# A change to a kernel

A Trainium2 kernel in raw Bass. Each change is traced through the code before it is run; then its result is given, and at the end why.

## The inputs

From the reference program:

~~~python
D_MODEL = 1024
BATCH = 1
SEQ = 512
DEPTH = 1
RET_HEADS = 4
RET_DK = 128
RET_DV = 256
RET_CHUNK = 128
ROPE_BASE = 10000.0
ATT_PATTERNS = ((128, 1), (512, 4), (2048, 16))
ATT_GROUPS = 3
ATT_HEADS_PER_GROUP = 4
ATT_HEADS = ATT_GROUPS * ATT_HEADS_PER_GROUP
ATT_DH = 128
ATT_QBLOCK = 128
REL_BUCKETS = 32
REL_MAX_EXACT = REL_BUCKETS // 2
REL_MAX_DIST = 2048
N_EXPERTS = 32
TOP_K = 4
D_EXPERT = D_MODEL
SWIGLU_LIMIT = 7.0
SWIGLU_ALPHA = 1.702
MOE_BLOCK = 128
EPS = 1e-6
GN_EPS = 1e-5
RET_QK_W = RET_HEADS * RET_DK
RET_V_W = RET_HEADS * RET_DV
ATT_W = ATT_HEADS * ATT_DH
ATT_OUT_W = ATT_HEADS_PER_GROUP * ATT_DH
IN_SPLITS = (RET_QK_W, RET_QK_W, RET_V_W, RET_V_W, ATT_W, ATT_W, ATT_W, D_MODEL, D_MODEL)
IN_W = 9728
MIX_WIDTH = D_MODEL
DA_HEADS = 4
DA_QK_DIM = 64
DA_V_DIM = 2 * DA_QK_DIM
DA_WIDTH = DA_HEADS * DA_V_DIM
GLA_HEADS = 4
GLA_V_DIM = 64
GLA_K_DIM = GLA_V_DIM // 2
GLA_WIDTH = GLA_HEADS * GLA_V_DIM
GLA_GATE_RANK = 16
GLA_GATE_NORM = 16.0
def setup_inputs(seed=0):
    out = dict(first_inputs(seed))
    for name, value in second_inputs(seed + 1).items():
        if name != "x":
            out[name + "_2"] = value
    for name, value in third_inputs(seed + 2).items():
        if name != "x":
            out[name + "_3"] = value
    return out
def setup_inputs(seed=0):
    import zlib
    import numpy as np
    out = dict(_drawn_inputs(seed))
    spreads = {}
    factors = {'b_mlp1': 5.074,
     'b_mlp2': 5.02,
     'rwkv_k_k_3': 6.966,
     'rwkv_ln_w_3': 8.0,
     'rwkv_ln_b_3': 8.0,
     'norm_final_3': 2.692}
    for name, (base, spread) in spreads.items():
        noise = np.random.default_rng([zlib.crc32(name.encode()), seed]).standard_normal(out[name].shape)
        drawn = base * np.exp(spread * noise) if base else spread * noise
        out[name] = jnp.asarray(drawn.astype(out[name].dtype))
    for name, factor in factors.items():
        out[name] = (out[name] * factor).astype(out[name].dtype)
    return out
~~~

## The kernel

This version passes the check below. Parts that the changes do not touch are left out, as marked.

~~~python
import math
from contextlib import ExitStack
import numpy as np
import concourse.bass as bass
from concourse import mybir
F32 = mybir.dt.float32
F32R = mybir.dt.float32r
I32 = mybir.dt.int32
ALU = mybir.AluOpType
ACT = mybir.ActivationFunctionType
AX = mybir.AxisListType.X
P = 128
D = 1024
S = 512
NT = S // P
KD = D // P
RING = 6
SLOT = 2048
# ... lines 19 to 21 left out
EXPERTS = 32
TOPK = 4
CAP = 128
SPILLS = S * TOPK // CAP - 1
FFN = 2816
FFN_T = FFN // P
RWKV_C = 32
# ... lines 29 to 33 left out
        first, _ = self.span.get(stage, (n, n))
# ... lines 35 to 40 left out
    parts, at = [], 0
# ... lines 42 to 47 left out
def rows(w, k0, nk, c0, n=512):
    return [(n, 0, n, w[k0 * P:(k0 + nk) * P, c0:c0 + n].rearrange("(k p) n -> p k n", p=P))]
class Kit:
    def __init__(self, nc, ctx, A, out, stream):
        self.nc, self.ctx, self.A, self.out, self.stream, self.scoped = nc, ctx, A, out, stream, []
# ... lines 53 to 55 left out
        self.ident = self.sb(ctx, "identity", [P, P])
        self.ones = self.sb(ctx, "ones", [P, P])
        self.ps = ctx.enter_context(nc.psum_tensor("psum", [P, 8, 512], F32))
# ... lines 59 to 66 left out
        self.moe_gathered, self.moe_scattered = self.sem("moe_gathered"), self.sem("moe_scattered")
        self.x_source, self.x_loaded = A["x"][0].rearrange("(t p) d -> p t d", p=P), self.sem("x_loaded")
    def sb(self, ctx, name, shape, dt=F32):
        return ctx.enter_context(self.nc.sbuf_tensor(name, shape, dt))
    def sem(self, name):
        sem = self.ctx.enter_context(self.nc.semaphore(name))
# ... lines 73 to 85 left out
    def load(self, eng, dst, src, **kw):
        eng.dma_start(dst, src, **kw).then_inc(self.loads, 16)
        self.loads_n += 16
# ... lines 89 to 99 left out
    def slot(self, n, width=512):
        return self.ring[:, n % RING, :].rearrange("p (k n) -> p k n", n=width)
    def issue(self, sp, n):
        for width, at, cols, src in self.stream.chunks[n]:
# ... lines 104 to 113 left out
    def use_T(self, pe, n, width, tile, src, out, last, m=P, sub=slice(None), nk=KD):
# ... lines 115 to 121 left out
def linear(K, stage, kind, src, per_unit, act=None, dve=None, act_runs_ahead=2):
    nc = K.nc
    first, last = K.stream.span[stage]
# ... lines 125 to 133 left out
    with nc.Block() as block:
# ... lines 135 to 138 left out
        def _(pe):
            for j in range(units):
# ... lines 141 to 143 left out
                k0 = 0
# ... lines 145 to 182 left out
class SplitWeights:
    def __init__(self, K, ctx, stage):
        self.K, self.nc = K, K.nc
        self.first, self.last = K.stream.span[stage]
        self.w = K.sb(ctx, f"{stage}_w", [P, 2, 2, HALF], F32R)
        self.rounded, self.split = K.sem(f"{stage}_rounded"), K.sem(f"{stage}_split")
# ... lines 189 to 200 left out
    def views(self, n, place):
        width = self.K.stream.chunks[n][0][0]
        r0, nr, _ = [h for h in self.halves[n] if h[2] == place][0]
        high, low = (self.w[:, place, part, 0:nr * width] for part in range(2))
        return self.K.ring[:, n % RING, r0 * width:(r0 + nr) * width], high, low
    def act_high(self, sc, n, place):
        raw, high, _ = self.views(n, place)
# ... lines 208 to 210 left out
    def pool(self, po):
        for n in range(self.first, self.last):
            for _, _, place in self.halves[n]:
                raw, high, low = self.views(n, place)
# ... lines 215 to 220 left out
    def used(self, ins, place):
        ins.then_inc(self.K.chunk_used if place else self.first_used, 1)
    def rows(self, out, x, w, r0, nr, opens, closes):
# ... lines 224 to 254 left out
def linear_split(K, stage, kind, src, per_unit, act=None, dve=None, act_runs_ahead=2, paired=True):
    nc = K.nc
    first, last = K.stream.span[stage]
# ... lines 258 to 266 left out
    with ExitStack() as ctx:
        W = SplitWeights(K, ctx, stage)
        rows_of = {}
        for j in range(units):
            at = 0
# ... lines 272 to 282 left out
        def split_source(eng, i):
            n, place = order[i]
            r, nr = rows_of[n, place]
            high = parts[:, place, 0, 0:nr, :]
# ... lines 287 to 358 left out
def load_columns(K, name, vectors, ctx):
    nc = K.nc
    at, r = {}, 0
    for key, v in vectors:
        at[key] = r
# ... lines 364 to 366 left out
    turned, copied = K.sem(f"{name}_turned"), K.sem(f"{name}_copied")
    with nc.sbuf_tensor(f"{name}_rows", [P, P], F32) as raw:
# ... lines 369 to 383 left out
def modulation(K, stage, c_cols, bias, gates, scale1, shift1, scale2, shift2, g1, g2):
    nc = K.nc
    first, last = K.stream.span[stage]
# ... lines 387 to 446 left out
def normalise(K, name, xn, scale, shift, dst):
    nc = K.nc
    squared, var, root, normed, turned = (K.sem(f"{name}_{s}") for s in ("squared", "var", "root", "normed", "turned"))
# ... lines 450 to 524 left out
def add_residual(K, stage, src, per_unit, gate=None):
# ... lines 526 to 570 left out
def retention(K, pair, retT):
    nc, A = K.nc, K.A
    first, _ = K.stream.span["ret"]
# ... lines 574 to 577 left out
    with ExitStack() as ctx:
# ... lines 579 to 591 left out
        ps = K.ps
        with nc.Block() as block:
# ... lines 594 to 643 left out
            def _(sc):
                W.act_high(sc, first, 0)
                W.act_high(sc, first, 1)
                for h in range(RH):
# ... lines 648 to 671 left out
                    nc.scalar.activation(retT[:, 2 * h:2 * h + 2, :], ps[:, 0:2, :], ACT.Copy).then_inc(out_done, 1)
# ... lines 673 to 766 left out
def dilated(K, pair, attT, T0, T12):
    nc = K.nc
    first, _ = K.stream.span["att"]
# ... lines 770 to 773 left out
    ps = K.ps
    with ExitStack() as ctx:
# ... lines 776 to 783 left out
        with nc.Block() as block:
# ... lines 785 to 788 left out
            def _(pe):
# ... lines 790 to 798 left out
                def turn_output(u):
# ... lines 800 to 802 left out
                    nc.tensor.transpose(ps[:, 7, 0:P], o[:, :], K.ident[:, :]).then_inc(o_turned, 1)
# ... lines 804 to 847 left out
            def _(sc):
# ... lines 849 to 851 left out
                def take_output(u):
                    sc.wait_ge(o_turned, u + 1)
                    nc.scalar.activation(attT[:, u // 4, u % 4::4], ps[:, 7, 0:P], ACT.Copy).then_inc(copied, 1)
                highs(first)
                for h in range(AH):
# ... lines 857 to 874 left out
                    for c in range(4):
# ... lines 876 to 882 left out
                        nc.scalar.activation(pT[:, :], ps[:, 4:6, :].rearrange("p a n -> p (a n)")[:, 0:6 * P],
                                             ACT.Copy).then_inc(p_ready, 1)
# ... lines 885 to 916 left out
def route(K, wr, br, posm, gate, gsplit, units, tokens, h_rows):
    nc = K.nc
    A = K.A
# ... lines 920 to 922 left out
    unit_e, unit_f, unit_at, unit_last = units
    h_bank = lambda t: K.ps[:, 4 + 2 * (t % 2):6 + 2 * (t % 2), :]
    E = EXPERTS
    with ExitStack() as ctx:
# ... lines 927 to 942 left out
        found = K.sb(ctx, "rt_found", [P, 2, SPILLS])
        with nc.Block() as block:
# ... lines 945 to 989 left out
            def _(ve):
# ... lines 991 to 1007 left out
                nc.vector.tensor_tensor(lg[:, :, :], lg[:, :, :], m8[:, :, 0:1].to_broadcast([P, NT, E]),
                                        ALU.subtract).then_inc(masked, 1)
# ... lines 1010 to 1048 left out
PER = 2 * 12
ROWS = S + P
class Experts:
    def __init__(self, K, bufs):
        self.K, self.nc, self.B = K, K.nc, bufs
# ... lines 1054 to 1063 stand in the diff
        self.y_stored, self.gathering, self.scattering = n_("y_stored"), n_("gathering"), n_("scattering")
        self.first = K.stream.span["moe"][0]
    def ring_slot(self, chunk):
        return (self.first + chunk) % RING
    def raw(self, j):
        return self.K.ring[:, self.ring_slot(j // 2), (j % 2) * HALF:(j % 2 + 1) * HALF]
    def act_high(self, sc, u, j):
        chunk = j // 2
        sc.wait_ge(self.landed[self.ring_slot(chunk)], u * 32 + 16 * (chunk // RING + 1))
        sc.wait_ge(self.used, u * PER + (j - HALVES + 1))
        self.nc.scalar.activation(self.B["high"][:, j % HALVES, :], self.raw(j), ACT.Copy).then_inc(self.high, 1)
    def act_first_high(self, sc, j):
# ... lines 1076 to 1082 stand in the diff
                .then_inc(self.low_dve, 1)
    def pool_low(self, po, u, j):
        po.wait_ge(self.high, u * PER + (j + 1))
        self.nc.gpsimd.tensor_tensor(self.B["low"][:, j % HALVES, :], self.raw(j),
# ... lines 1087 to 1096 stand in the diff
                part(eng, u, j)
            elif ahead:
                part(eng, u + 1, j - PER)
    def dve_pick(self, ve, v, first=False):
        nc, B = self.nc, self.B
# ... lines 1102 to 1132 stand in the diff
        flat = lambda part: B["xe"][:, part, :, :].rearrange("p k n -> p (k n)")
        self.nc.vector.tensor_tensor(flat(1), self.K.ps[:, 4:6, :].rearrange("p a n -> p (a n)"),
# ... lines 1135 to 1186 stand in the diff
        if not first:
            po.wait_ge(self.x_turned, v)
        po.sem_inc(self.gathering, 1)
# ... lines 1190 to 1212 stand in the diff
        self.nc.scalar.activation(self.B["xe"][:, 0, :, :].rearrange("p k n -> p (k n)"),
# ... lines 1214 to 1241 stand in the diff
        nc.tensor.matmul(out, B["eye"][:, :], B["slot_base"][:, :], start=True, stop=False)
        for t in range(NT):
            ins = nc.tensor.matmul(out, B["pick"][:, t, :], B["gcol"][:, t, :], start=False, stop=(t == NT - 1))
        ins.then_inc(self.placed, 1)
    def pe_x_turn(self, pe, v):
        pe.wait_ge(self.gathered, v * 16 + 16)
        for k in range(KD):
            ins = self.nc.tensor.transpose(self.K.ps[:, 4 + k // 4, (k % 4) * P:(k % 4 + 1) * P],
                                           self.B["xg"][:, k * P:(k + 1) * P], self.K.ident[:, :])
        ins.then_inc(self.x_turned, 1)
    def pe_unit(self, pe, u, ahead=True):
        nc, ps, B = self.nc, self.K.ps, self.B
        def turn(c):
# ... lines 1255 to 1267 stand in the diff
                                     start=(k0 + k + part == 0 and not started), stop=False)
            self.wait_low(pe, u, j)
            for k in range(2):
                ins = nc.tensor.matmul(out, lhs[:, 0, k0 + k, :], low[:, k, :], start=False, stop=(k0 + k == KD - 1))
            ins.then_inc(self.used, 1)
# ... lines 1273 to 1297 stand in the diff
    nc, A, ring = K.nc, K.A, K.stream
    first, last = ring.span["moe"]
    unit_e, unit_f, unit_at, unit_last = units
    h_rows, y_rows = rows
    assert last - first == RING and 12 % RING == 0 and PER % HALVES == 0 and PER % 6 == 0
    loads0 = K.loads_n
# ... lines 1304 to 1319 stand in the diff
        made, b1_high, b1_ready = K.sem("moe_made"), K.sem("moe_b1_high"), K.sem("moe_b1_ready")
        gate_turned, gate_copied, b2_ready = K.sem("moe_gate_turned"), K.sem("moe_gate_copied"), K.sem("moe_b2_ready")
        bias_done, y_started = K.sem("moe_bias_done"), K.sem("moe_y_started")
        pair = lambda t: K.ps[:, 6 * ((t + 1) % 2):6 * ((t + 1) % 2) + 2, :]
        with nc.Block() as block:
# ... lines 1325 to 1336 stand in the diff
                n1 = sp.value_load(unit_last[0:1, 0:1], min_val=EXPERTS - 1, max_val=EXPERTS + SPILLS - 1)
                for t in range(NT):
                    sp.wait_ge(y_started, t + 1)
                    sp.dma_start(y_rows[t * P:(t + 1) * P, :], K.x[:, t, :]).then_inc(X.y_stored, 16)
                sp.dma_start(y_rows[S:S + P, :], K.x[:, 0, :]).then_inc(X.y_stored, 16)
                with sp.Fori(0, n1) as u:
                    e = sp.value_load(unit_e[0:1, bass.ds(u, 1)], min_val=0, max_val=EXPERTS - 1)
                    for chunk in range(RING):
                        refill(u, e, chunk)
                    e = sp.value_load(unit_e[0:1, bass.ds(u + 1, 1)], min_val=0, max_val=EXPERTS - 1)
                    for chunk in range(RING, 12):
                        refill(u, e, chunk)
                e = sp.value_load(unit_e[0:1, bass.ds(n1, 1)], min_val=0, max_val=EXPERTS - 1)
# ... lines 1350 to 1355 stand in the diff
                K.load(sp, K.x[:, :, :], y_rows[0:S, :].rearrange("(t p) d -> p t d", p=P))
                sp.wait_ge(K.loads, K.loads_n)
            @block.vector
# ... lines 1359 to 1380 stand in the diff
                for j in range(HALVES):
                    X.dve_low(ve, 0, j)
                for t in range(NT):
                    ve.wait_ge(bias_done, t + 1)
# ... lines 1385 to 1388 left out
                with ve.Fori(0, n1) as u:
                    X.dve_unit(ve, u)
                X.dve_unit(ve, n1, ahead=False)
            @block.gpsimd
# ... lines 1393 to 1400 stand in the diff
                with po.Fori(0, n1) as u:
                    X.pool_unit(po, u)
                X.pool_unit(po, n1, ahead=False)
            @block.scalar
            def _(sc):
                n1 = sc.value_load(unit_last[0:1, 0:1], min_val=EXPERTS - 1, max_val=EXPERTS + SPILLS - 1)
                for j in range(HALVES):
                    X.act_first_high(sc, j)
                for chunk in range(RING):
                    K.wait_chunk(sc, first + chunk)
                    sc.nop().then_inc(X.landed[X.ring_slot(chunk)], 16)
                sc.wait_ge(K.loads, loads0 + 96)
                nc.scalar.activation(B["b1"][:, :], b1raw, ACT.Copy).then_inc(b1_high, 1)
# ... lines 1414 to 1418 left out
            def _(pe):
                n1 = pe.value_load(unit_last[0:1, 0:1], min_val=EXPERTS - 1, max_val=EXPERTS + SPILLS - 1)
                pe.nop().then_inc(X.a_turned, 4)
                pe.nop().then_inc(K.chunk_used, RING)
# ... lines 1423 to 1443 left out
def block1(K):
    nc, A = K.nc, K.A
    with ExitStack() as ctx:
        gates = K.sb(ctx, "b1_gates", [P, 2, D])
        mods = K.sb(ctx, "b1_mods", [P, 4, KD])
        cols, at = load_columns(K, "b1_cols", [("c", A["c"][0]), ("g_mix", A["g_mix"][0]), ("g_ffn", A["g_ffn"][0])], ctx)
# ... lines 1450 to 1483 left out
        with ExitStack() as mctx:
            posm = K.sb(mctx, "moe_posm", [P, NT, EXPERTS + 1])
            gate = K.sb(mctx, "moe_gate", [P, NT, EXPERTS + 1])
            gsplit = K.sb(mctx, "moe_gsplit", [P, NT, 2, EXPERTS], F32R)
            n = EXPERTS + SPILLS + 1
            units = (K.sb(mctx, "unit_e", [P, n], I32), K.sb(mctx, "unit_f", [P, n]), K.sb(mctx, "unit_at", [P, n]),
                     K.sb(mctx, "unit_last", [P, 1], I32))
            rows = [nc.dram_tensor(f"moe_{s}_rows", (ROWS, D), F32, kind="Internal").ap() for s in ("h", "y")]
# ... lines 1492 to 1496 left out
def attention_out(K, attT, merge):
    nc = K.nc
    first, last = K.stream.span["att_o"]
# ... lines 1500 to 1521 left out
GH, GDK, GDV, GC = 4, 32, 64, 64
# ... lines 1523 to 1545 left out
def group_norm(K, name, view, groups, width, eps, centre=False):
# ... lines 1547 to 1570 left out
def turn_tiles(K, name, sources, dests, scale=None):
    nc = K.nc
    turned, copied = K.sem(f"{name}_turned"), K.sem(f"{name}_copied")
    with nc.Block() as block:
        @block.tensor
        def _(pe):
            for i, src in enumerate(sources):
# ... lines 1578 to 1581 left out
                ins.then_inc(turned, 1)
        @block.scalar
        def _(sc):
            for i, dst in enumerate(dests):
                sc.wait_ge(turned, i + 1)
# ... lines 1587 to 1589 left out
def diff_attention(K, name, qT, kT, v, TB, neg_lam, a_out):
    nc, ps = K.nc, K.ps
    scores, biased, maxed, softmax, mixed, turned, pT_ready, av, stored = (
        K.sem(f"{name}_{n}") for n in "scores biased maxed softmax mixed turned pT av stored".split())
    U = DH * NT
    with ExitStack() as ctx:
# ... lines 1596 to 1600 left out
        with nc.Block() as block:
            @block.tensor
            def _(pe):
# ... lines 1604 to 1613 left out
                for u in range(U):
# ... lines 1615 to 1623 left out
                    ins.then_inc(turned, 1)
# ... lines 1625 to 1632 left out
            def _(sc):
                for u in range(U):
# ... lines 1635 to 1640 left out
                    sc.wait_ge(turned, u + 1)
                    if u:
                        sc.wait_ge(av, u)
                    nc.scalar.activation(pT[:, 0:n], ps[:, 4, 0:n], ACT.Copy).then_inc(pT_ready, 1)
# ... lines 1645 to 1648 left out
            def _(ve):
# ... lines 1650 to 1662 left out
                for u in range(U):
# ... lines 1664 to 1669 left out
                    if u >= 2:
                        ve.wait_ge(turned, u - 1)
# ... lines 1672 to 1674 left out
def gla(K, glrT, gqk, gv, gr, b_out):
    nc, ps, A = K.nc, K.ps, K.A
    zdone, absd, ln_in, lndone, la_ready, cum, sub, expd, decd, qk_ready, turned, qkT_ready, scored, masked = (
        K.sem(f"gla_{n}") for n in "z abs ln_in ln la cum sub exp dec qk turned qkT scored masked".split())
    kv_done, kv_used, state_ready, o_done = (K.sem(f"gla_{n}") for n in "kv kv_used state o".split())
    loads0 = K.loads_n
    W = GH * GDK
    with ExitStack() as ctx:
# ... lines 1683 to 1694 left out
        at = K.sb(ctx, "gla_at", [P, NT, GH, P])
# ... lines 1696 to 1699 left out
        with nc.Block() as block:
# ... lines 1701 to 1707 left out
            def _(pe):
# ... lines 1709 to 1724 left out
                ins.then_inc(turned, 1)
# ... lines 1726 to 1753 left out
            def _(sc):
# ... lines 1755 to 1764 left out
                sc.wait_ge(turned, 1)
                nc.scalar.activation(qT[:, :], ps[:, 4, :], ACT.Copy)
                nc.scalar.activation(kT[:, :], ps[:, 5, :], ACT.Copy).then_inc(qkT_ready, 1)
            @block.vector
            def _(ve):
# ... lines 1770 to 1780 left out
                nc.vector.tensor_tensor(flat(el), ps[:, 2, :], flat(z), ALU.subtract).then_inc(sub, 1)
# ... lines 1782 to 1826 left out
    nc, ps, A = K.nc, K.ps, K.A
# ... lines 1828 to 1873 left out
def block2(K):
    nc, A = K.nc, K.A
    with ExitStack() as ctx:
        cols, at = load_columns(K, "b2_cols", [("g1", A["attn_norm_g_2"][0]), ("g2", A["ffn_norm_g_2"][0]),
# ... lines 1878 to 1880 left out
        with ExitStack() as mix:
# ... lines 1882 to 1893 left out
            first, last = K.stream.span["b2_lr"]
# ... lines 1895 to 1976 left out
HD = 64
# ... lines 1978 to 2003 left out
    nc, ps, A = K.nc, K.ps, K.A
# ... lines 2005 to 2045 left out
def causal_attention(K, qkT, v, neg_f, y):
    nc, ps, A = K.nc, K.ps, K.A
    scores, biased, diag, maxed, softmax, turned, pT_ready, av, stored = (
# ... lines 2049 to 2161 left out
def rwkv_prepare(K, feat, col, alpha, beta, decay_end, sgT, vtok, bonus):
    nc, ps, A = K.nc, K.ps, K.A
    n_ = lambda s: K.sem(f"rp_{s}")
    tanhd, wdone, sigw, adone, siga, sqd, nsum, nclamp, nroot, bsum, exps, prod, bonusd, vt, vc = (
        n_(s) for s in "tanh w sigw a siga sq nsum nclamp nroot bsum exp prod bonus vt vc".split())
# ... lines 2167 to 2169 left out
    with ExitStack() as ctx:
        w2 = K.sb(ctx, "rp_w2", [P, 512])
# ... lines 2172 to 2271 left out
def rwkv_scan(K, rho, alpha, beta, kappa, decay_end, vtok, y, spare):
    nc, ps, A = K.nc, K.ps, K.A
    n_ = lambda s: K.sem(f"rs_{s}")
    tr, tok_ready, ab, ak, mb, ab_m, ak_m, mb_m, t_ready, off_ready, xd, x_ready, tx, t_new = (
        n_(s) for s in "tr tok ab ak mb abm akm mbm t off x xready tx tnew".split())
    zd, r_ready, ud, u_ready, p6, rho_ready, y0_ready, ghd, gh_ready, ch, s_ready, yd, y_ready = (
        n_(s) for s in "z rready u uready p6 rho y0 gh ghready chain state y yready".split())
    loads0 = K.loads_n
    H = RW_H
    L = len(LEVELS)
    with ExitStack() as ctx:
        masks = K.sb(ctx, "rs_masks", [P, 4 + L, P])
        id2 = K.sb(ctx, "rs_id2", [P, HD])
        tok = K.sb(ctx, "rs_tokb", [P, 3, 512])
# ... lines 2286 to 2290 left out
        T, TT, X = by_head(K.hT[:, 4:6, :]), by_head(K.hT[:, 6:8, :]), by_head(spare)
        off = K.sb(ctx, "rs_offb", [P, H, P])
        halves = akT[:, :, :].rearrange("p (a b) n -> p a (b n)", a=2)
        at, un = (halves[:, i, :].rearrange("p (h d) -> p h d", d=HD) for i in range(2))
# ... lines 2295 to 2299 left out
        R = off
        two = lambda b: ps[:, b:b + 2, :].rearrange("p m (c n) -> p (m c) n", n=P)
        mask = lambda i: masks[:, i, :].unsqueeze(1).to_broadcast([P, H, P])
        ident = K.ident[:, :].unsqueeze(1).to_broadcast([P, H, P])
        head = lambda i, hh: tok[:, i, (hh % 4) * P + (hh // 4) * HD:(hh % 4) * P + (hh // 4) * HD + HD]
        with nc.Block() as block:
# ... lines 2306 to 2310 left out
            def _(pe):
                pe.wait_ge(K.loads, loads0 + 32)
                for t in range(NT):
# ... lines 2314 to 2321 left out
                    if t:
                        pe.wait_ge(y_ready, t)
# ... lines 2324 to 2411 left out
            def _(sc):
                for t in range(NT):
                    sc.wait_ge(tr, t + 1)
                    nc.scalar.activation(tok[:, :, :], ps[:, 0:3, :], ACT.Copy).then_inc(tok_ready, 1)
# ... lines 2416 to 2425 left out
            def _(ve):
                ve.wait_ge(K.loads, loads0 + 32)
                nc.vector.memset(st[:, 0, :, :], 0.0).then_inc(s_ready, 1)
                for t in range(NT):
# ... lines 2430 to 2434 left out
                    nc.vector.tensor_tensor(T[:, :, :], ident, T[:, :, :], ALU.subtract).then_inc(t_new, 1)
# ... lines 2436 to 2470 left out
                    nc.vector.tensor_copy(R[:, :, 0:HD].rearrange("p (m c) d -> p m c d", m=2),
                                          tok[:, 0, :].rearrange("p (c m d) -> p m c d", m=2, d=HD)).then_inc(r_ready, 1)
# ... lines 2473 to 2500 left out
                    nc.vector.tensor_tensor(y[:, t, :].rearrange("p (c m d) -> p m c d", m=2, d=HD),
                                            ps[:, 6:8, 0:256].rearrange("p m (c d) -> p m c d", d=HD),
                                            y0[:, :, :].rearrange("p (m c) d -> p m c d", m=2), ALU.add)\
                        .then_inc(y_ready, 1)
# ... lines 2505 to 2507 left out
    nc, ps, A = K.nc, K.ps, K.A
# ... lines 2509 to 2537 left out
def conv_up(K, stage, pair, cw, ffT):
    nc = K.nc
    first, last = K.stream.span[stage]
    units = FFN_T // 2
    copied, conv, sig, made = (K.sem(f"cu_{n}") for n in "copied conv sig made".split())
    with ExitStack() as ctx:
# ... lines 2544 to 2550 left out
        with nc.Block() as block:
# ... lines 2552 to 2566 left out
            def _(sc):
                for j in range(units + 1):
                    for i in range(4):
# ... lines 2570 to 2578 left out
                        if j and i == 3:
# ... lines 2580 to 2582 left out
                            nc.scalar.activation(sg, c[:, 0:2, :], ACT.Sigmoid).then_inc(sig, 1)
            @block.vector
            def _(ve):
                steps = 0
                for j in range(units):
# ... lines 2588 to 2603 left out
                    ve.wait_ge(sig, j + 1)
# ... lines 2605 to 2607 left out
def block3(K):
    nc, A = K.nc, K.A
    with ExitStack() as ctx:
# ... lines 2611 to 2615 left out
        cols, at = load_columns(K, "b3_cols", vectors, ctx)
# ... lines 2617 to 2683 left out
def shape_constants():
# ... lines 2685 to 2704 left out
    c["k_hot1"] = np.concatenate(hot, 1)
    c["k_before"] = (p < f).astype(np.float32)
    spans = S // CAP - 1
    ids = np.stack([np.repeat(np.arange(EXPERTS), spans), np.tile(CAP * (1 + np.arange(spans)), EXPERTS)])
# ... lines 2709 to 2716 stand in the diff
    same = p // GC == f // GC
    c["k_gla_tri"] = np.stack([same & (p <= f), same], 1).astype(np.float32)
    c["k_gla_heads"] = (p // GDK == np.arange(GH * GDV)[None, :] // GDV).astype(np.float32)
    bands = []
    for win in WINDOWS:
        inside = (f - p >= 0) & (f - p < win)
        eye = (p == f).astype(np.float32)
        head = inside / np.minimum(f + 1, win).astype(np.float32) - eye
        before = ((f + P - p) < win) / np.float32(win)
# ... lines 2726 to 2732 left out
    c["k_id2"] = (p % HD == np.arange(HD)[None, :]).astype(np.float32)
    chunk = p // RWKV_C == f // RWKV_C
    def joins(n):
        return (p // (2 * n) == f // (2 * n)) & (p % (2 * n) >= n) & (f % (2 * n) < n)
    c["k_rwkv"] = np.stack([joins(1), chunk & (p < f), chunk & (p <= f)] + [joins(n).T for n in LEVELS] + [joins(1).T],
                           1).astype(np.float32)
# ... lines 2739 to 2745 stand in the diff
    stream = Stream()
    for plan in PLANS:
        plan(stream, A)
    with ExitStack() as ctx:
        K = Kit(nc, ctx, A, out, stream)
# ... lines 2751 to 2765 left out
    arrays, A = {}, {}
# ... lines 2767 to 2770 left out
        A[name] = nc.dram_tensor(f"in_{name}", a.shape, mybir.dt.from_np(a.dtype), kind="ExternalInput").ap()
# ... lines 2772 to 2785 left out
~~~

## The check

Each version is built for the chip and then run in the instruction-level simulator with its race detector on. The run must end, and the outputs must be finite and agree with the reference within bounds. A version can fail by a data race, a semaphore race, a deadlock, NaN or inf, wrong values, a read of memory that it has not written, or a refusal by the build. The simulator fills memory that was never written with NaN and refuses most reads of bytes that still belong to an earlier tile. The race detector takes semaphore waits and drains, with what follows from them, as order. Queue order serves between TensorE's matmuls and transposes, except in the row-tile case below; on another engine it does not order a compute instruction's write after an earlier compute instruction's read, whatever the distance. It also counts as data races, when nothing orders them, two engines on one PSUM bank and 32-partition quadrant, reads included; two matmuls from different row tiles of one tiling mode into one bank and quadrant; and two Pool instructions in which different Q7 cores both read or both write the same 16 partitions, the cores being counted from each operand's start partition. A wait on an engine's compute instruction covers its earlier compute instructions. Most reads of SBUF or PSUM bytes last written under another tensor's name are refused, padding included.

## Change 1, to the kernel above

~~~diff
--- before.py
+++ after.py
@@ -1054,10 +1054,11 @@
         n_ = lambda s: K.sem(f"moe_{s}")
         self.used, self.high, self.low_dve, self.low_pool = n_("used"), n_("high"), n_("low_dve"), n_("low_pool")
         self.picked, self.placed, self.read, self.staged = n_("picked"), n_("placed"), n_("read"), n_("staged")
-        self.live, self.esel = n_("live"), n_("esel")
+        self.esel = n_("esel")
         self.gathered, self.scattered = K.moe_gathered, K.moe_scattered
         self.x_turned, self.xe_high, self.xe = n_("x_turned"), n_("xe_high"), n_("xe")
         self.clamped, self.sig, self.act_done = n_("clamped"), n_("sig"), n_("act_done")
+        self.kept, self.aimed, self.retired = n_("kept"), n_("aimed"), n_("retired")
         self.a_turned, self.aT_high, self.aT = n_("a_turned"), n_("aT_high"), n_("aT")
         self.y_ready = n_("y_ready")
         self.landed = [n_(f"landed{i}") for i in range(RING)]
@@ -1076,7 +1077,7 @@
         self.K.wait_chunk(sc, self.first + j // 2)
         self.nc.scalar.activation(self.B["high"][:, j, :], self.raw(j), ACT.Copy).then_inc(self.high, 1)
     def dve_low(self, ve, u, j):
-        if j % 6 < 4:
+        if j % 6 < 5:
             ve.wait_ge(self.high, u * PER + (j + 1))
             self.nc.vector.tensor_tensor(self.B["low"][:, j % HALVES, :], self.raw(j),
                                          self.B["high"][:, j % HALVES, :].bitcast(F32), ALU.subtract)\
@@ -1087,10 +1088,10 @@
                                      self.B["high"][:, j % HALVES, :].bitcast(F32), ALU.subtract)\
             .then_inc(self.low_pool, 1)
     def wait_low(self, eng, u, j):
-        if j % 6 in (4, 5):
-            eng.wait_ge(self.low_pool, u * (PER // 3) + (j // 6 * 2 + j % 6 - 3))
+        if j % 6 == 5:
+            eng.wait_ge(self.low_pool, u * (PER // 6) + (j // 6 + 1))
         else:
-            eng.wait_ge(self.low_dve, u * (PER // 3 * 2) + (j // 6 * 4 + j % 6 + 1))
+            eng.wait_ge(self.low_dve, u * (PER // 6 * 5) + (j // 6 * 5 + j % 6 + 1))
     def split(self, part, eng, u, js, ahead):
         for j in js:
             if j < PER:
@@ -1102,31 +1103,24 @@
         e = ve.value_load(B["unit_e"][0:1, bass.ds(v, 1)], min_val=0, max_val=EXPERTS - 1)
         if not first:
             ve.wait_ge(self.placed, v)
-        nc.vector.tensor_copy(B["gcol"][:, :, 2:4], B["gsplit"][:, :, :, bass.ds(e, 1)].rearrange("p t s a -> p t (s a)"))
-        nc.vector.scalar_tensor_tensor(B["pick"][:, :, :], B["iota"].unsqueeze(1).to_broadcast([P, NT, CAP]),
-                                       B["unit_at"][:, bass.ds(v, 1)],
-                                       B["posm"][:, :, bass.ds(e, 1)].to_broadcast([P, NT, CAP]), ALU.add, ALU.is_equal)\
+        at, pos = B["unit_at"][:, bass.ds(v, 1)], B["ps_posm"][:, :, bass.ds(e, 1)]
+        nc.vector.tensor_copy(B["gcol"][:, :, 2:4], B["ps_gate"][:, :, :, bass.ds(e, 1)].rearrange("p t s a -> p t (s a)"))
+        nc.vector.scalar_tensor_tensor(B["gcol"][:, :, 0:1], pos, at, B["from_end"].unsqueeze(2), ALU.subtract, ALU.subtract)
+        nc.vector.scalar_tensor_tensor(B["pick"][:, :, :], pos.to_broadcast([P, NT, CAP]), at,
+                                       B["iota"].unsqueeze(1).to_broadcast([P, NT, CAP]), ALU.subtract, ALU.is_equal)\
             .then_inc(self.picked, 1)
-    def dve_stage(self, ve, v):
+    def dve_stage(self, ve, v, first=False):
         nc, B = self.nc, self.B
         ve.wait_ge(self.placed, v + 1)
-        nc.vector.tensor_copy(B["found"][:, :], self.K.ps[:, 2, 0:4]).then_inc(self.read, 1)
-        ve.wait_ge(self.read, v + 1)
-        nc.vector.scalar_tensor_tensor(B["source"][:, :], B["found"][:, 1:2], B["negslot"][:, 0:1], B["found"][:, 0:1],
-                                       ALU.mult, ALU.add)
-        nc.vector.scalar_tensor_tensor(B["next"][:, 0:1], B["found"][:, 1:2], B["negslot"][:, 0:1], B["found"][:, 0:1],
-                                       ALU.mult, ALU.add)
-        nc.vector.tensor_tensor(B["next"][:, 1:2], B["found"][:, 2:3], B["found"][:, 3:4], ALU.add)\
+        if not first:
+            ve.wait_ge(self.kept, v)
+        nc.vector.tensor_scalar(B["source"][:, :], B["ps_place"][:, 0:1], -1.0, None, ALU.mult)
+        nc.vector.tensor_reduce(B["gate_u"][:, bass.ds(v, 1)], B["ps_place"][:, 2:4], AX, ALU.add)\
             .then_inc(self.staged, 1)
     def dve_esel(self, ve, v):
         B = self.B
-        self.nc.vector.tensor_tensor(B["esel"][:, :], B["row32"][0:64, 0:1].to_broadcast([64, CAP]),
-                                     B["unit_f"][0:64, bass.ds(v, 1)].to_broadcast([64, CAP]), ALU.is_equal)\
-            .then_inc(self.esel, 1)
-    def dve_now(self, ve, v):
-        ve.wait_ge(self.staged, v + 1)
-        ve.wait_ge(self.y_ready, v * 2 + 2)
-        self.nc.vector.tensor_copy(self.B["now"][:, :], self.B["next"][:, :])
+        self.nc.vector.tensor_scalar(B["esel"][:, :], B["ps_row"].to_broadcast([64, CAP]),
+                                     B["unit_f"][0:64, bass.ds(v, 1)], None, ALU.is_equal).then_inc(self.esel, 1)
     def dve_xe_low(self, ve, v):
         B = self.B
         ve.wait_ge(self.xe_high, v + 1)
@@ -1135,52 +1129,69 @@
                                      flat(0).bitcast(F32), ALU.subtract).then_inc(self.xe, 1)
     def dve_y(self, ve, u, m):
         B = self.B
-        ve.wait_ge(self.used, u * PER + (16 + 4 * m + 4))
+        if m == 0:
+            ve.wait_ge(self.scattered, u * 16 + 16)
+        ve.wait_ge(self.used, u * PER + (PER - 1 + m))
         self.nc.vector.scalar_tensor_tensor(B["ye"][:, m * 512:(m + 1) * 512], self.K.ps[:, 6 + m, :],
-                                            B["now"][:, 1:2], B["gates_f"][:, m * 512:(m + 1) * 512], ALU.mult, ALU.mult)\
-            .then_inc(self.y_ready, 1)
+                                            B["gate_u"][:, bass.ds(u, 1)], B["gates_f"][:, m * 512:(m + 1) * 512],
+                                            ALU.mult, ALU.mult).then_inc(self.y_ready, 1)
     def dve_unit(self, ve, u, ahead=True):
         nc, B = self.nc, self.B
+        def low(*js):
+            self.split(self.dve_low, ve, u, js, ahead)
         def low_of_turned(c):
             ve.wait_ge(self.aT_high, u * 4 + (c + 1))
             out = B["aT"][:, :, 2 * c:2 * c + 2, :]
-            nc.vector.tensor_tensor(out[:, 1, :, :].rearrange("p a b -> p (a b)"),
-                                    self.K.ps[:, 3, (c % 2) * 256:(c % 2) * 256 + 256],
+            nc.vector.tensor_tensor(out[:, 1, :, :].rearrange("p a b -> p (a b)"), self.K.ps[:, 3, 0:256],
                                     out[:, 0, :, :].rearrange("p a b -> p (a b)").bitcast(F32), ALU.subtract)\
                 .then_inc(self.aT, 1)
-        for c in range(4):
-            self.split(self.dve_low, ve, u, range(4 * c + 6, 4 * c + 9), ahead)
+        def clamp(c):
             up = self.K.ps[:, c % 2, :]
-            glu, lin = B["glu"][:, c % 2, :], B["lin"][:, c % 2, :]
             ve.wait_ge(self.used, u * PER + (4 * c + 4))
-            nc.vector.tensor_scalar(glu, up[:, 0:256], 7.0, None, ALU.min)
-            nc.vector.tensor_scalar(lin, up[:, 256:512], 7.0, -7.0, ALU.min, ALU.max).then_inc(self.clamped, 1)
-            ve.wait_ge(self.clamped, u * 8 + (2 * c + 9))
-            nc.vector.scalar_tensor_tensor(lin, lin, 1.0, glu, ALU.add, ALU.mult).then_inc(self.clamped, 1)
-            ve.wait_ge(self.clamped, u * 8 + (2 * c + 10))
+            nc.vector.tensor_scalar(B["glu"][:, c % 2, :], up[:, 0:256], 7.0, None, ALU.min).then_inc(self.clamped, 1)
+            nc.vector.tensor_scalar(up[:, 256:512], up[:, 256:512], 7.0, -7.0, ALU.min, ALU.max).then_inc(self.clamped, 1)
+            ve.wait_ge(self.clamped, u * 12 + (3 * c + 8))
+            nc.vector.scalar_tensor_tensor(B["lin"][:, c % 2, :], up[:, 256:512], 1.0, B["glu"][:, c % 2, :],
+                                           ALU.add, ALU.mult).then_inc(self.clamped, 1)
+        def multiply(c):
             ve.wait_ge(self.sig, u * 4 + (c + 1))
-            ve.wait_ge(self.a_turned, u * 4 + (c + 3))
-            nc.vector.tensor_tensor(B["a"][:, c % 2, :], lin, B["sig"][:, c % 2, :], ALU.mult).then_inc(self.act_done, 1)
-            if c:
-                low_of_turned(c - 1)
-            if c == 1 and ahead:
-                self.dve_stage(ve, u + 1)
-            if c == 3:
-                ve.wait_ge(self.scattered, u * 16 + 16)
-                nc.vector.tensor_copy(B["target"][:, :], B["now"][:, 0:1]).then_inc(self.live, 1)
-            self.split(self.dve_low, ve, u, (4 * c + 9,), ahead)
-        self.split(self.dve_low, ve, u, (24,), ahead)
-        low_of_turned(3)
+            ve.wait_ge(self.clamped, u * 12 + (3 * c + 9))
+            nc.vector.tensor_tensor(B["a"][:, c % 2, :], B["lin"][:, c % 2, :], B["sig"][:, c % 2, :], ALU.mult)\
+                .then_inc(self.act_done, 1)
+        low(6, 7, 8)
+        clamp(0)
+        low(9)
+        multiply(0)
+        if ahead:
+            self.dve_stage(ve, u + 1)
+        low(10, 11, 12)
+        clamp(1)
+        low(13)
+        multiply(1)
+        low_of_turned(0)
+        low(14, 15, 16)
+        clamp(2)
+        low(17)
+        multiply(2)
+        low_of_turned(1)
+        low(18, 19, 20)
+        clamp(3)
+        low(21)
+        multiply(3)
+        low_of_turned(2)
+        low(22, 23)
         if ahead:
             self.dve_esel(ve, u + 1)
-        self.split(self.dve_low, ve, u, (25,), ahead)
-        self.dve_y(ve, u, 0)
+        low(24)
+        low_of_turned(3)
+        low(25)
         if ahead:
             self.dve_xe_low(ve, u + 1)
-        self.split(self.dve_low, ve, u, (26, 27), ahead)
+        low(26, 27)
+        self.dve_y(ve, u, 0)
+        low(28)
         self.dve_y(ve, u, 1)
         if ahead:
-            self.dve_now(ve, u + 1)
             self.dve_pick(ve, u + 2)
     def pool_gather(self, po, v, first=False):
         po.wait_ge(self.staged, v + 1)
@@ -1190,23 +1201,33 @@
         self.nc.gpsimd.indirect_dma_start(self.B["xg"][:, :], None, self.B["h_rows"],
                                           bass.IndirectOffsetOnAxis(ap=self.B["source"][:, 0:1], axis=0))\
             .then_inc(self.gathered, 16)
+    def pool_keep(self, po, u):
+        po.wait_ge(self.gathered, u * 16 + 16)
+        po.wait_ge(self.aimed, u + 1)
+        po.sem_inc(self.retired, 1)
+        self.nc.gpsimd.tensor_copy(self.B["rows"][:, :], self.B["source"][:, :]).then_inc(self.kept, 1)
+    def pool_aim(self, po, u):
+        po.wait_ge(self.kept, u + 1)
+        po.wait_ge(self.scattered, u * 16 + 16)
+        po.sem_inc(self.retired, 1)
+        self.nc.gpsimd.tensor_copy(self.B["target"][:, :], self.B["rows"][:, :]).then_inc(self.aimed, 1)
     def pool_scatter(self, po, u):
-        po.wait_ge(self.live, u + 1)
+        po.wait_ge(self.aimed, u + 2)
         po.wait_ge(self.y_ready, u * 2 + 4)
         po.sem_inc(self.scattering, 1)
         self.nc.gpsimd.indirect_dma_start(self.B["y_rows"],
                                           bass.IndirectOffsetOnAxis(ap=self.B["target"][:, 0:1], axis=0),
                                           self.B["ye"][:, :], None, compute_op=ALU.add).then_inc(self.scattered, 16)
     def pool_unit(self, po, u, ahead=True):
-        for j in (10, 11):
-            self.pool_low(po, u, j)
+        self.pool_keep(po, u)
         if ahead:
             self.pool_gather(po, u + 1)
-        for j in (16, 17, 22, 23):
-            self.pool_low(po, u, j)
+        self.pool_low(po, u, 11)
+        self.pool_low(po, u, 17)
+        self.pool_aim(po, u)
+        self.pool_low(po, u, 23)
         if ahead:
-            for j in (4, 5):
-                self.pool_low(po, u + 1, j)
+            self.pool_low(po, u + 1, 5)
         self.pool_scatter(po, u)
     def act_xe(self, sc, v):
         sc.wait_ge(self.x_turned, v + 1)
@@ -1214,28 +1235,36 @@
                                   self.K.ps[:, 4:6, :].rearrange("p a n -> p (a n)"), ACT.Copy).then_inc(self.xe_high, 1)
     def act_unit(self, sc, u, ahead=True):
         nc, B = self.nc, self.B
-        def turn(c):
-            sc.wait_ge(self.a_turned, u * 4 + (c + 5))
-            nc.scalar.activation(B["aT"][:, 0, 2 * c:2 * c + 2, :].rearrange("p a b -> p (a b)"),
-                                 self.K.ps[:, 3, (c % 2) * 256:(c % 2) * 256 + 256], ACT.Copy).then_inc(self.aT_high, 1)
-        for c in range(4):
-            self.split(self.act_high, sc, u, range(4 * c + 6, 4 * c + 9), ahead)
-            sc.wait_ge(self.clamped, u * 8 + (2 * c + 9))
+        def high(*js):
+            self.split(self.act_high, sc, u, js, ahead)
+        def sigmoid(c):
+            sc.wait_ge(self.clamped, u * 12 + (3 * c + 7))
             sc.wait_ge(self.act_done, u * 4 + (c + 3))
             nc.scalar.activation(B["sig"][:, c % 2, :], B["glu"][:, c % 2, :], ACT.Sigmoid, scale=1.702)\
                 .then_inc(self.sig, 1)
-            if c:
-                turn(c - 1)
-            self.split(self.act_high, sc, u, (4 * c + 9,), ahead)
-        self.split(self.act_high, sc, u, (22, 23), ahead)
-        turn(3)
-        self.split(self.act_high, sc, u, (24,), ahead)
+        def turned(c):
+            sc.wait_ge(self.a_turned, u * 4 + (c + 5))
+            nc.scalar.activation(B["aT"][:, 0, 2 * c:2 * c + 2, :].rearrange("p a b -> p (a b)"),
+                                 self.K.ps[:, 3, 0:256], ACT.Copy).then_inc(self.aT_high, 1)
+        high(6, 7, 8, 9)
+        sigmoid(0)
+        high(10, 11, 12, 13)
+        sigmoid(1)
+        turned(0)
+        high(14, 15, 16, 17)
+        sigmoid(2)
+        turned(1)
+        high(18, 19, 20, 21)
+        sigmoid(3)
+        turned(2)
+        high(22, 23, 24)
+        turned(3)
         if ahead:
             self.act_xe(sc, u + 1)
-        self.split(self.act_high, sc, u, range(25, 30), ahead)
+        high(25, 26, 27, 28, 29)
     def pe_place(self, pe, v, first=False):
         nc, B = self.nc, self.B
-        out = self.K.ps[:, 2, 0:4]
+        out = B["ps_place"]
         pe.wait_ge(self.picked, v + 1)
         if not first:
             pe.wait_ge(self.staged, v)
@@ -1255,13 +1284,12 @@
             pe.wait_ge(self.act_done, u * 4 + (c + 5))
             pe.wait_ge(self.aT, u * 4 + (c + 4))
             for i in range(2):
-                at = (c % 2) * 256 + i * P
-                ins = nc.tensor.transpose(ps[:, 3, at:at + P], B["a"][:, c % 2, i * P:(i + 1) * P], self.K.ident[:, :])
+                ins = nc.tensor.transpose(ps[:, 3, i * P:(i + 1) * P], B["a"][:, c % 2, i * P:(i + 1) * P],
+                                          self.K.ident[:, :])
             ins.then_inc(self.a_turned, 1)
-        def product(out, lhs, j, started):
+        def product(out, lhs, j, k0, started):
             pe.wait_ge(self.high, u * PER + (j + 1))
             high, low = (B[n][:, j % HALVES, :].rearrange("p (k n) -> p k n", n=512) for n in ("high", "low"))
-            k0 = 2 * (j % 4)
             for part in range(2):
                 for k in range(2):
                     nc.tensor.matmul(out, lhs[:, part, k0 + k, :], high[:, k, :],
@@ -1273,25 +1301,25 @@
         pe.wait_ge(self.xe, u + 1)
         pe.wait_ge(self.esel, u + 1)
         for c in range(4):
-            pe.wait_ge(self.clamped, u * 8 + (2 * c + 5))
+            pe.wait_ge(self.clamped, u * 12 + (3 * c + 3))
             nc.tensor.matmul(ps[:, c % 2, :], B["esel"][:, :], B["b1"][:, c * 512:(c + 1) * 512], start=True, stop=False)
             for i in range(4):
-                product(ps[:, c % 2, :], B["xe"], 4 * c + i, True)
+                product(ps[:, c % 2, :], B["xe"], 4 * c + i, 2 * i, True)
             if c:
                 turn(c - 1)
             if c == 0 and ahead:
                 self.pe_place(pe, u + 1)
         for j in range(16, 24):
-            m = (j - 16) // 4
-            if j in (16, 20):
+            k, m = (j - 16) // 2, j % 2
+            if k == 0:
                 pe.wait_ge(self.y_ready, u * 2 + (m + 1))
             if m == 0:
-                pe.wait_ge(self.aT, u * 4 + (j - 16 + 5))
-            product(ps[:, 6 + m, :], B["aT"], j, False)
-            if j == 17:
+                pe.wait_ge(self.aT, u * 4 + (k + 5))
+            product(ps[:, 6 + m, :], B["aT"], j, 2 * k, False)
+            if j == 17 and ahead:
+                self.pe_x_turn(pe, u + 1)
+            if j == 18:
                 turn(3)
-            if j == 18 and ahead:
-                self.pe_x_turn(pe, u + 1)
 def expert_source(A, e, chunk):
     return A["w_experts"][bass.ds(e, 1), chunk].rearrange("e p n -> p (e n)")
 def mixture(K, posm, gate, gsplit, units, rows, gates_f):
@@ -1304,16 +1332,19 @@
     with ExitStack() as ctx:
         sb = lambda name, shape, dt=F32: K.sb(ctx, f"moe_{name}", shape, dt)
         lane = lambda i: K.hT[:, i, :].rearrange("p (b n) -> p b n", b=2)
-        iota, flags, slots = sb("iota", [P, CAP]), sb("flags", [P, NT, 4]), sb("slots", [P, 8])
+        iota, from_end, slots = sb("iota", [P, CAP]), sb("from_end", [P, NT]), sb("slots", [P, 8])
         b1raw, b2, gT = K.hT[0:64, 0:4, :].rearrange("p a n -> p (a n)"), sb("b2", [EXPERTS, D]), sb("gT", [EXPERTS, S])
-        B = {"posm": posm, "gsplit": gsplit, "unit_e": unit_e, "unit_f": unit_f, "unit_at": unit_at, "gates_f": gates_f,
+        table = K.ps[:, 2, :]
+        B = {"ps_posm": table[:, 0:NT * EXPERTS].rearrange("p (t e) -> p t e", e=EXPERTS),
+             "ps_gate": table[:, 128:384].rearrange("p (t s e) -> p t s e", s=2, e=EXPERTS),
+             "ps_row": K.ps[0:64, 2, 384:385], "ps_place": table[:, 388:392], "from_end": from_end[:, :],
+             "unit_e": unit_e, "unit_f": unit_f, "unit_at": unit_at, "gates_f": gates_f,
              "h_rows": h_rows, "y_rows": y_rows, "iota": iota[:, :],
              "sig": lane(4), "glu": lane(5), "lin": lane(6), "a": lane(7),
              "b1": sb("b1", [64, 2 * D], F32R), "eye": sb("eye", [P, P], F32R), "slot_base": sb("slot_base", [P, 4], F32R),
-             "negslot": slots[:, 4:5], "row32": slots[:, 5:6], "gcol": sb("gcol", [P, NT, 4], F32R),
-             "pick": sb("pick", [P, NT, CAP], F32R), "esel": sb("esel", [64, CAP], F32R), "found": sb("found", [P, 4]),
-             "source": sb("source", [P, 1], I32), "target": sb("target", [P, 1], I32), "next": sb("next", [P, 2]),
-             "now": sb("now", [P, 2]), "xg": sb("xg", [P, D]), "xe": sb("xe", [P, 2, KD, CAP], F32R),
+             "gate_u": sb("gate_u", [P, EXPERTS + SPILLS + 1]), "gcol": sb("gcol", [P, NT, 4], F32R),
+             "pick": sb("pick", [P, NT, CAP], F32R), "esel": sb("esel", [64, CAP], F32R), "source": sb("source", [P, 1], I32),
+             "rows": sb("rows", [P, 1], I32), "target": sb("target", [P, 1], I32), "xg": sb("xg", [P, D]), "xe": sb("xe", [P, 2, KD, CAP], F32R),
              "aT": sb("aT", [P, 2, KD, CAP], F32R), "ye": sb("ye", [P, D]),
              "high": sb("high", [P, HALVES, HALF], F32R), "low": sb("low", [P, HALVES, HALF], F32R)}
         X = Experts(K, B)
@@ -1325,12 +1356,15 @@
             @block.sync
             def _(sp):
                 K.load(sp, iota[:, :], A["k_iota"])
-                K.load(sp, flags[:, :, :], A["k_flags"])
+                K.load(sp, from_end[:, :], A["k_from_end"])
                 K.load(sp, slots[:, :], A["k_slots"])
                 for i in range(2):
                     K.load(sp, K.hT[32 * i:32 * i + 32, 0:4, :].rearrange("p a n -> p (a n)"), A["b_experts"])
                 K.load(sp, b2[:, :], A["b_mlp2"][0])
                 def refill(u, e, chunk):
+                    if chunk % 3 == 2:
+                        X.wait_low(sp, u, 2 * chunk)
+                        sp.sem_inc(X.retired, 1)
                     X.wait_low(sp, u, 2 * chunk + 1)
                     sp.dma_start(K.ring[:, X.ring_slot(chunk), :], expert_source(A, e, (chunk + RING) % 12))\
                         .then_inc(X.landed[X.ring_slot(chunk)], 16)
@@ -1350,6 +1384,8 @@
                 for chunk in range(RING):
                     refill(n1, e, chunk)
                 for n in range(last, min(last + RING, len(ring.chunks))):
+                    X.wait_low(sp, n1, 2 * (n - last + RING))
+                    sp.sem_inc(X.retired, 1)
                     X.wait_low(sp, n1, 2 * (n - last + RING) + 1)
                     K.issue(sp, n)
                 sp.wait_ge(X.scattered, n1 * 16 + 32)
@@ -1359,22 +1395,24 @@
             def _(ve):
                 n1 = ve.value_load(unit_last[0:1, 0:1], min_val=EXPERTS - 1, max_val=EXPERTS + SPILLS - 1)
                 ve.wait_ge(K.loads, loads0 + 96)
-                nc.vector.tensor_copy(B["gcol"][:, :, :], flags[:, :, :])
+                nc.vector.tensor_copy(B["gcol"][:, :, 0:2], slots[:, 1:3].unsqueeze(1).to_broadcast([P, NT, 2]))
+                nc.vector.tensor_copy(B["ps_posm"], posm[:, :, 0:EXPERTS])
+                nc.vector.tensor_copy(B["ps_gate"], gsplit[:, :, :, :].bitcast(F32))
+                nc.vector.tensor_copy(B["ps_row"], slots[0:64, 5:6])
                 nc.vector.tensor_copy(B["slot_base"][:, :], slots[:, 0:4])
-                nc.vector.tensor_copy(B["target"][:, :], slots[:, 0:1])
+                nc.vector.tensor_scalar(B["target"][:, :], slots[:, 0:1], -1.0, None, ALU.mult)
                 nc.vector.tensor_copy(B["eye"][:, :], K.ident[:, :]).then_inc(made, 1)
                 ve.wait_ge(made, 1)
-                ve.nop().then_inc(X.clamped, 8)
+                ve.nop().then_inc(X.clamped, 6)
                 ve.nop().then_inc(X.act_done, 4)
                 ve.nop().then_inc(X.aT, 4)
                 ve.nop().then_inc(X.y_ready, 2)
+                X.dve_esel(ve, 0)
                 X.dve_pick(ve, 0, True)
-                X.dve_esel(ve, 0)
                 nc.vector.tensor_tensor(b2[:, :], b2[:, :], gates_f[0:EXPERTS, :], ALU.mult).then_inc(b2_ready, 1)
                 ve.wait_ge(gate_turned, 1)
                 nc.vector.tensor_copy(gT[:, :], K.ps[0:EXPERTS, 3, :]).then_inc(gate_copied, 1)
-                X.dve_stage(ve, 0)
-                X.dve_now(ve, 0)
+                X.dve_stage(ve, 0, True)
                 ve.wait_ge(b1_high, 1)
                 nc.vector.tensor_tensor(B["b1"][32:64, :], b1raw[32:64, :], B["b1"][32:64, :].bitcast(F32), ALU.subtract)\
                     .then_inc(b1_ready, 1)
@@ -1393,8 +1431,8 @@
             def _(po):
                 n1 = po.value_load(unit_last[0:1, 0:1], min_val=EXPERTS - 1, max_val=EXPERTS + SPILLS - 1)
                 X.pool_gather(po, 0, True)
-                for j in (4, 5):
-                    X.pool_low(po, 0, j)
+                X.pool_low(po, 0, 5)
+                po.nop().then_inc(X.aimed, 1)
                 po.wait_ge(X.y_stored, 16 * (NT + 1))
                 nc.gpsimd.indirect_dma_start(y_rows, bass.IndirectOffsetOnAxis(ap=B["target"][:, 0:1], axis=0),
                                              K.x[:, 0, :], None, compute_op=ALU.add).then_inc(X.scattered, 16)
@@ -2709,8 +2747,8 @@
     c["k_spans"] = np.broadcast_to(ids.astype(np.float32), (P, 2, EXPERTS * spans)).copy()
     c["k_iota"] = np.broadcast_to(np.arange(CAP, dtype=np.float32), (P, CAP)).copy()
     tok, slot = np.arange(S).reshape(NT, P).T, np.arange(P)
-    c["k_flags"] = np.stack([tok - S, np.ones_like(tok), 0 * tok, 0 * tok], 2).astype(np.float32)
-    c["k_slots"] = np.stack([S + slot, 0 * slot, 0 * slot, 0 * slot, -slot, slot % EXPERTS, 0 * slot, 0 * slot], 1)\
+    c["k_from_end"] = (tok - S).astype(np.float32)
+    c["k_slots"] = np.stack([-S - slot, 0 * slot, 0 * slot, 0 * slot, 0 * slot, slot % EXPERTS, 0 * slot, 0 * slot], 1)\
         .astype(np.float32)
     q = np.arange(640)
     c["k_hot2"] = hot_rows(511 - q, 511 - q >= 0, 128)
@@ -2739,7 +2777,7 @@
     return c
 def expert_layout(w1, b1, w2):
     w1 = w1[0].reshape(EXPERTS, 2, 4, P, 4, 256, 2).transpose(0, 4, 1, 3, 2, 6, 5).reshape(EXPERTS, 8, P, SLOT)
-    w2 = w2[0].reshape(EXPERTS, 2, 4, P, 2, 512).transpose(0, 4, 1, 3, 2, 5).reshape(EXPERTS, 4, P, SLOT)
+    w2 = w2[0].reshape(EXPERTS, 4, 2, P, 2, 512).transpose(0, 1, 3, 4, 2, 5).reshape(EXPERTS, 4, P, SLOT)
     b1 = b1[0].reshape(EXPERTS, 4, 256, 2).transpose(0, 1, 3, 2).reshape(EXPERTS, 2 * D)
     return {"w_experts": np.concatenate([w1, w2], 1), "b_experts": b1}
 def build(nc, A, out):
~~~

### Trace

1. Hunks in order.
- Semaphores: `live` goes; `kept`, `aimed`, `retired` come.
- `dve_low`/`pool_low`/`wait_low`: DVE takes j%6 of 0 to 4, Pool only 5.
- `dve_pick`, `dve_stage`, `dve_esel`: read tables in PSUM bank 2; `found`, `next`, `now` go; `gate_u` and `source` are written; `dve_now` goes.
- `dve_y`, `dve_unit`: W2 thresholds, clamp in place in banks 0/1, `clamped` 12 per unit, `a_turned` wait removed.
- Pool: `pool_keep` (source to `rows`), `pool_aim` (rows to `target`).
- ACT: reordered; bank 3 uses only columns 0:256.
- PE: bank 3 single-buffered; W2 alternates banks 6/7; `turn(3)` and `pe_x_turn` swap.
- Setup: tables, constants, SP refill waits, nops; `expert_layout` of w2.

2. Split counts. PER is 24, HALVES 6 (units start at j=6). Pool makes 4 per unit: j=5, 11, 17, 23 give counts 1 to 4, matching `j // 6 + 1`. DVE makes 20: j=4 gives 5, j=6 gives 6, j=22 gives 20. The DVE list covers 6 to 28 without gaps; 29 is Pool's `pool_low(u + 1, 5)`. Consistent.

3. Refill. Chunk 2 holds halves 4 (DVE) and 5 (Pool), so one wait is too few. `if chunk % 3 == 2` adds the wait on the even half; chunks 0 and 1 are DVE only, where the later half covers the earlier. The tail waits on both for all n. ACT's raw reads precede through `high`. `retired` is incremented by SP and Pool but no printed line waits on it, so no wait can be met wrongly.

4. Place arithmetic. gcol column 0 is pos − at − (tok − S). Where picked, pos − at = slot, so the sum with base −S − slot is −tok; times −1 gives tok. An empty slot gives S + slot. Magnitudes stay near 640, like the old constants. Columns 2:4 sum to the gate. Column 1 is zero from `slots[:, 1:3]`. Initial `target` is S + slot again.

5. Does the place matmul damage the tables in bank 2? Columns are posm 0:128, gate 128:384, row 384, place 388:392: disjoint. `start=True` clears bits over the bank; per the Trainium skill's PSUM page only bits are cleared, and unwritten bytes keep data readable by VectorE. The tables are never accumulated on. VectorE writes there are F32, so the four-byte write rule holds.

6. Does DVE touch bank 2 while PE places? The same page makes any two engines on one bank and quadrant a collision. Place(0) waits `picked` 1; `dve_esel(0)` now precedes that pick, so it is covered. Next DVE bank-2 access is stage(0), behind `placed` 1. In unit u, place(u+1) waits `picked` u+2 (end of unit u−1); DVE then does lows, clamp(0), multiply(0), none in bank 2, and stage(u+1) waits `placed` u+2. `dve_esel(u+1)` and `dve_pick(u+2)` follow that; place(u+2) waits for that pick. Always alternating. The setup writes to bank 2 precede `made`. Lines 1385 to 1388 and PE setup are left out; printed setup banks are 3, 6/7 and 0/1.

7. Operand rules. Each `scalar_tensor_tensor` has one PSUM tensor: pos with `from_end`, pos with `iota`, up with `glu`. `esel` uses PSUM in0 and an SBUF scalar. All start at partition 0. `gate_u` has 48 columns and v stays within them. `from_end` is loaded and the load count stays 96.

8. Clamp, c=0, u=0: nop gives 6; glu 7, PSUM clamp 8, product 9. Sigmoid waits 7, the product waits 8, multiply waits 9. PE before c waits 12u+3c+3: for c=2, 9, the product of c=0; for c=0 of unit 1, 15 = 6+9, c=2 of unit 0. Banks 0/1 are safe.

9. Write after read, with the `a_turned` wait gone. multiply(2) rewrites `a[0]`, read by turn(0): `low_of_turned(0)` came before it, and its `aT_high` follows turn(0). multiply(3) has `low_of_turned(1)`; multiply(0) of the next unit has (2), multiply(1) has (3). `lin[0]` rewritten in clamp(2) was read by multiply(0): turn(0) waits `act_done` for it, so the same chain orders it. `glu[0]`: multiply(0) waited on both `sig` and `clamped` 9.

10. Bank 3. turn(c) waits `aT` 4u+c+4, which is `low_of_turned(c−1)`, after ACT's read. A single buffer suffices.

11. `gate_u[u]` is written and read by DVE without a direct wait. Place(u+1) waits `staged` u+1, and stage(u+1) waits for that place; in the last unit the path is staged, gathered, `x_turned`, `xe_high`, waited by `dve_xe_low`. Ordered.

12. Pool chain. stage(1) waits `kept` 1: keep(0), itself after gather(0), so `source` is free. keep(0) waits `aimed` 1 (the nop); aim(0) waits `kept` 1 and `scattered` 16, the initial scatter, then makes `aimed` 2; scatter(0) waits 2 and `y_ready` 4. Middle u: aim waits 16u+16, which is scatter(u−1). Last: SP waits n1*16+32. No buffer is reused early.

13. W2. The new layout gives chunk k, halves m, two rows blocks of 128: j=16+2k+m, k0=2k, right. Starts fall at j=16 (bank 6) and 17 (bank 7); `y_ready` 2u+1 and 2u+2 cover their previous reads. `dve_y` waits 24u+23 (j=22) and 24u+24 (j=23), the last in each bank.

14. Deadlock? high 24 needs `used` 19 (j=18); j=18 needs low_of_turned(1) and low 18, both before. turn(3) needs multiply(3), whose highs to 21 need only `used` 16. j=17 needs Pool 17, after gather(u+1), which needs stage after multiply(0). j=22 needs low_of_turned(3), after low 24 (`used` 19). high 25 follows `act_xe`, behind x_turn after j=17. low 27 needs `used` 22 (j=21); low 28 needs 23. Pool 23 sits behind aim(u), needing only scatter(u−1). `pool_low(u+1, 5)` needs `used` 24. No cycle found.

15. Weighing: no fault stands. Space growth is under a few hundred bytes. The riskiest new access is the DVE table read in bank 2 beside PE's place; `ve.wait_ge(self.placed, v)` with `pe.wait_ge(self.picked, v + 1)` closes it. Residual doubt lies in left-out setup lines. The forecast is a pass.

Verdict before the run: it passes the check (chance of passing: 84 in 100).

### Result

The version passed the check. It also gave the right result on a Trainium2 chip.

## Why change 1 passed

A near version failed with a data race:

~~~text
RaceCondition: Single-core race (core 0)
WRITE(moe_ye) without proper synchronization with prior op READ(moe_ye) that updates moe_scattered to 544, but this WRITE only waited on moe_scattered >= 528. The prior op is SDMA packets on SWDGE queue 0 (qPoolDynamic) engines 0,1,2,3,4,5,6,7,8,9,10,11,12,13,14,15 (#67 on engine 0).
Prior Instruction I-6989 :  PL DMACopy out=[dt.float32@moe_y_rows_set:[[1024, 640], [1, 1024]]] in=[dt.float32@moe_ye_set:[[1024, 128], [1, 1024]], dt.int32@moe_target_set:[[1, 128], [1, 1]], R[Pool_last_index_6987]] queue=qPoolDynamic mode=Copy oob_is_err=True cce_op=AluOpType.add single_packet=False ant_dge_precooked=False  update:S[moe_scattered]+=16
[cut]
~~~

From that version to this one:

~~~diff
--- before.py
+++ after.py
@@ -1130,4 +1130,6 @@
     def dve_y(self, ve, u, m):
         B = self.B
+        if m == 0:
+            ve.wait_ge(self.scattered, u * 16 + 16)
         ve.wait_ge(self.used, u * PER + (PER - 1 + m))
         self.nc.vector.scalar_tensor_tensor(B["ye"][:, m * 512:(m + 1) * 512], self.K.ps[:, 6 + m, :],
@@ -1361,5 +1363,7 @@
                 K.load(sp, b2[:, :], A["b_mlp2"][0])
                 def refill(u, e, chunk):
-                    X.wait_low(sp, u, 2 * chunk)
+                    if chunk % 3 == 2:
+                        X.wait_low(sp, u, 2 * chunk)
+                        sp.sem_inc(X.retired, 1)
                     X.wait_low(sp, u, 2 * chunk + 1)
                     sp.dma_start(K.ring[:, X.ring_slot(chunk), :], expert_source(A, e, (chunk + RING) % 12))\
@@ -1382,4 +1386,5 @@
                 for n in range(last, min(last + RING, len(ring.chunks))):
                     X.wait_low(sp, n1, 2 * (n - last + RING))
+                    sp.sem_inc(X.retired, 1)
                     X.wait_low(sp, n1, 2 * (n - last + RING) + 1)
                     K.issue(sp, n)
~~~

The easiest place to break is reuse of the single `B["ye"]` buffer: the scatter-add reads it while the next unit's `dve_y` overwrites it. The old kernel protected it in `dve_unit`, where at `c == 3` DVE itself waited `scattered` before writing `target`. Change 1 moves that wait to Pool's `pool_aim`. DVE then needs its own, and has it: `if m == 0: ve.wait_ge(self.scattered, u * 16 + 16)`.

The near version lacks exactly that line. Its message names the pair: a write of `moe_ye` against the scatter's read that brings `moe_scattered` to 544, with only 528 waited. The first scatter gives 16 and scatter(u) gives 16u+32, so 544 is scatter(32) and the write is likely `dve_y(33, 0)`. The added wait asks 33*16+16 = 544.

The 528 is likely indirect: `aim(32)` waits 32*16+16, and `low_pool` carries that to DVE. The wait for 544 in `aim(33)` comes too late, since only Pool's half 23, the next unit's half 5 where there is one, and the scatter itself follow it, and `dve_y(33, 0)` waits `used` only through half 22.

The rule comes from the check's race detector and the message; the Trainium skill's DMA page agrees that the completion semaphore is the order available. The refill and tail hunks also differ, but the message does not concern them.

The trace in hindsight. Right outcome, but the decisive risk was not argued. Step 12 follows `source`, `rows` and `target` and ends "No buffer is reused early"; step 13 gives only the `used` waits of `dve_y`. Neither cites the `scattered` wait that protects `ye`, the one place where the near version failed, and step 15 names the bank 2 table instead.

Recounted, steps 2, 7 and 8 hold: 20 DVE and 4 Pool halves per unit, `clamped` 15 for unit 1, loads 96, `gate_u` 48 columns.

Step 6 leaned on left-out setup lines; the pass settles that doubt for the simulator, and the chip run gave the right result. The `placed`/`picked` alternation it closes is a real risk, correctly closed.

To carry over. When a change moves a wait on a DMA's completion from one engine to another, list every buffer that DMA reads, and check that each engine which rewrites one is still ordered after the DMA's completion: by a wait for the full count, directly or through a chain, or by what else follows from waits and drains.
